# A change to a kernel

A Trainium2 kernel in Tile. Each change is traced through the code before it is run; then its result is given, and at the end why.

## The inputs

From the reference program:

~~~python
D_MODEL = 1024
BATCH = 1
SEQ = 1024
DEPTH = 1
D_MIX = D_MODEL
ATTN_HEADS = 8
ATTN_HEAD_DIM = 64
ATTN_WIDTH = ATTN_HEADS * ATTN_HEAD_DIM
MLSTM_HEADS = 4
MLSTM_HEAD_DIM = 128
MLSTM_WIDTH = MLSTM_HEADS * MLSTM_HEAD_DIM
DILATED_PATTERNS = ((128, 1), (512, 4), (2048, 16))
ATTN_BLOCK = 128
ROPE_THETA = 500000.0
ROPE_DIM = ATTN_HEAD_DIM // 4
CONV_WIDTH = 4
MLSTM_CHUNK = 64
D_FF = 4 * D_MODEL
PLE_DIM = 256
RMS_EPS = 1e-6
IN_PROJ_WIDTH = 3 * ATTN_WIDTH + 4 * MLSTM_WIDTH + 2 * MLSTM_HEADS
kernel_name = "hymba_dilated_attn_mlstm_block"
_first_inputs = setup_inputs
~~~

The reference program's inputs, by name, type and shape:

~~~text
x: float32 [1, 1024, 1024]
p: float32 [1, 1, 1024, 256]
norm_mix_g: float32 [1, 1024]
w_in: float32 [1, 1024, 3592]
conv_w: float32 [1, 4, 1024]
conv_b: float32 [1, 1024]
gate_b: float32 [1, 8]
mlstm_norm_g: float32 [1, 512]
w_out: float32 [1, 1024, 1024]
norm_mlp_g: float32 [1, 1024]
w_up: float32 [1, 1024, 4096]
w_down: float32 [1, 4096, 1024]
norm_ple_g: float32 [1, 1024]
w_ple_gate: float32 [1, 1024, 1024]
w_ple: float32 [1, 256, 1024]
final_norm_g: float32 [1024]
~~~

## The kernel

This version passes the check below. Parts that the changes do not touch are left out, as marked.

~~~python
import math
from contextlib import ExitStack
import numpy as np
import concourse.bass as bass
import concourse.tile as tile
from concourse import mybir
from concourse._compat import with_exitstack
F32 = mybir.dt.float32
F32R = mybir.dt.float32r
AF = mybir.ActivationFunctionType
ALU = mybir.AluOpType
PSUM = bass.MemoryType.PSUM
DRAM = bass.MemoryType.DRAM
P = 128
D = 1024
T = 1024
KT = D // P
CH = 512
NCH = T // CH
NB = T // P
AH, AHD = 8, 64
MH, MHD = 4, 128
FF = 4096
PLE = 256
EPS = 1e-6
THETA = 500000.0
PATTERNS = ((128, 1), (512, 4), (2048, 16))
LOW = -1.0e38
GC = 2 * MH
WT = 4 * (256 + GC)
C_GMIX, C_GMLP, C_GPLE, C_GFIN = 0, 8, 16, 24
C_CW = 32
C_CB = 64
C_MG = 72
C_GB = 76
NCOL = 80
@with_exitstack
def layer_kernel(ctx, tc, xT, wqk, wv, wvg, wmv, wmqk, wmo, wout, wup, wdown, wpg, wple, pT,
                 cols, cosT, sinT, biasT, identT, maskT, lastT, belowT, outT):
    nc = tc.nc
    V, S, G, PE = nc.vector, nc.scalar, nc.gpsimd, nc.tensor
    const = ctx.enter_context(tc.tile_pool(name="const", bufs=1))
    act = ctx.enter_context(tc.tile_pool(name="act", bufs=8))
    op = ctx.enter_context(tc.tile_pool(name="op", bufs=14))
    wp_scope = ExitStack()
    wp = wp_scope.enter_context(tc.tile_pool(name="wp", bufs=3))
    dram = ctx.enter_context(tc.tile_pool(name="dram", bufs=1, space=DRAM))
    def pair(name, dt=F32R):
        t = act.tile([P, 2, T], dt, name=name, tag="act")
        return t[:, 0], t[:, 1]
    def unit(name, dt=F32R):
        return op.tile([P, T], dt, name=name, tag="op")
    ident = const.tile([P, P], F32, name="ident")
    col = const.tile([P, NCOL], F32, name="col")
    nc.sync.dma_start(col, cols)
    ones = const.tile([P, 1], F32, name="ones")
    V.memset(ones, 1.0)
    mhalf = const.tile([P, NB], F32, name="mhalf")
    V.memset(mhalf, -0.5)
    def load_w(src, name, n=KT * P, eng=V, raw=None):
        if raw is None:
            raw = wp.tile([P, WT], F32, name=name + "_r", tag="wr", bufs=1)
        nc.sync.dma_start(raw[:, :n], src)
        hi = wp.tile([P, WT], F32R, name=name + "_h", tag="wh")
        lo = wp.tile([P, WT], F32R, name=name + "_l", tag="wl")
        S.copy(hi[:, :n], raw[:, :n])
        eng.tensor_tensor(lo[:, :n], raw[:, :n], hi.bitcast(F32)[:, :n], op=ALU.subtract)
        return hi, lo
    def split(hl, src, scale=None):
        hi, lo = hl
        if scale is None:
            S.copy(hi, src)
            V.tensor_tensor(lo, src, hi.bitcast(F32), op=ALU.subtract)
        else:
            S.activation(hi, src, AF.Copy, scale=scale)
            V.scalar_tensor_tensor(lo, src, scale, hi.bitcast(F32), op0=ALU.mult, op1=ALU.subtract)
        return hl
    def mm3(ps, wh, wl, xh, xl, start, stop, more=False):
        PE.matmul(ps, wh, xh, start=start, stop=False, skip_group_check=more)
        PE.matmul(ps, wh, xl, start=False, stop=False, skip_group_check=more)
        PE.matmul(ps, wl, xh, start=False, stop=stop, skip_group_check=more)
    def proj_chunk(pool, w, acts, evac, name, c, kt_w=P, m=P, off=0):
        wh, wl = w
        n = len(acts)
        ps = pool.tile([P, CH], F32, name=name, tag="mm")
        sl = c if isinstance(c, slice) else slice(c * CH, (c + 1) * CH)
        ps = ps[:, :sl.stop - sl.start]
        for k in range(n):
            o = off + k * kt_w
            mm3(ps[:m], wh[:, o:o + m], wl[:, o:o + m], acts[k][0][:, sl], acts[k][1][:, sl], k == 0, k == n - 1)
        evac(ps, c, sl)
    def proj(*args, **kw):
        for c in range(NCH):
            proj_chunk(*args, c=c, **kw)
    def col_sum(ps, src, off=0, start=True, stop=True, n=NB):
        for j in range(n):
            PE.matmul(ps[:, off + j:off + j + 1], src[:, j * P:(j + 1) * P], ones, start=start,
                      stop=stop and (start or j == n - 1))
    def bcast_rows(ps, c, n=NB):
        for j in range(n):
            PE.transpose(ps[:, j * P:(j + 1) * P], c[:, j:j + 1].to_broadcast([P, P]), ident)
    def rstd_cols(dst, ssum, tmp):
        V.tensor_scalar(tmp, ssum, 1.0 / D, EPS, op0=ALU.mult, op1=ALU.add)
        G.tensor_tensor(dst, tmp, mhalf, op=ALU.pow)
    mixd = dram.tile([4, P, T], F32, name="mixd")
    mixmd = dram.tile([MH - 1, P, T], F32, name="mixmd")
    qkd = dram.tile([2 * MH, P, T], F32, name="qkd")
    vd = dram.tile([2, P, NB, 256], F32, name="vd")
    KD = 6
    hd = dram.tile([KD, P, T], F32, name="hd")
    hs = dram.tile([KT, P, T], F32, name="hs")
    zd = dram.tile([FF // P // 2, P, 2, T], F32, name="zd")
    ed = dram.tile([KT // 2, P, 2, T], F32, name="ed")
    sgd = dram.tile([MH, P, T], F32, name="sgd")
    arow = dram.tile([MH, T // 256, 384], F32, name="arow")
    mix_scope = ExitStack()
    sm = mix_scope.enter_context(tc.tile_pool(name="sm", bufs=4))
    pmm = mix_scope.enter_context(tc.tile_pool(name="pmm", bufs=3, space=PSUM))
    at_scope = ExitStack()
    mp = at_scope.enter_context(tc.tile_pool(name="mp", bufs=2))
    pss = at_scope.enter_context(tc.tile_pool(name="pss", bufs=2, space=PSUM))
    pst = at_scope.enter_context(tc.tile_pool(name="pst", bufs=2, space=PSUM))
    psa = at_scope.enter_context(tc.tile_pool(name="psa", bufs=1, space=PSUM))
    rstdB = sm.tile([P, T], F32, name="rstdB", bufs=1)
    rcol = sm.tile([P, NB], F32, name="rcol", bufs=1)
    Bcol = sm.tile([P, NB, MH], F32, name="Bcol", bufs=1)
    gcol = sm.tile([P, NB, GC], F32, name="gcol", bufs=1)
    Wcol = sm.tile([P, NB, MH], F32, name="Wcol", bufs=1)
    dec = sm.tile([P, MH, NB], F32, name="dec", bufs=1)
    emm = sm.tile([P, NB, MH], F32, name="emm", bufs=1)
    ghalf = sm.tile([P, MH], F32, name="ghalf", bufs=1)
    def temp(name):
        return mp.tile([P, T], F32, name=name, tag="P", bufs=4)
    X = []
    w0 = []
    for i in range(2):
        raw = unit("wr", F32)
        w0.append([wp.tile([P, WT], F32R, name="wqk_" + t, tag="w" + t) for t in "hl"])
        for at in ((slice(0, 256), slice(256, T)) if i == 0 else (slice(0, T),)):
            nc.sync.dma_start(raw[:, at], wqk[4 * i, :, at])
            if i == 0 and at.start == 0:
                xr = unit("xr", F32)
                for c in range(NCH):
                    nc.sync.dma_start(xr[:, c * CH:(c + 1) * CH], xT[0, :, c * CH:(c + 1) * CH])
            S.copy(w0[i][0][:, at], raw[:, at])
            V.tensor_tensor(w0[i][1][:, at], raw[:, at], w0[i][0].bitcast(F32)[:, at], op=ALU.subtract)
            if i == 0 and at.start == 0:
                x0 = pair("x")
                for c in range(NCH):
                    sl = slice(c * CH, (c + 1) * CH)
                    split((x0[0][:, sl], x0[1][:, sl]), xr[:, sl], col[:, C_GMIX:C_GMIX + 1])
                X.append(x0)
    ssum = psa.tile([P, CH], F32, name="ssum", tag="a")
    acc = {}
    for k in range(KT):
        if k:
            xr = unit("xr", F32)
            nc.sync.dma_start(xr, xT[k])
            X.append(split(pair("x"), xr, col[:, C_GMIX + k:C_GMIX + k + 1]))
        S.activation(xr, xr, AF.Square)
        eng = G if k in (1, 3) else V
        if eng in acc:
            eng.tensor_tensor(acc[eng], acc[eng], xr, op=ALU.add)
        else:
            acc[eng] = xr
        if k == 5:
            V.tensor_tensor(acc[V], acc[V], acc[G], op=ALU.add)
    col_sum(ssum, acc[V])
    nc.sync.dma_start(ident, identT)
    rtmp = sm.tile([P, NB], F32, name="rtmp", bufs=1)
    rstd_cols(rcol, ssum[:, :NB], rtmp)
    for c in range(NCH):
        bps = pss.tile([P, CH], F32, name="bps", tag="s")
        bcast_rows(bps, rcol[:, c * NB // 2:(c + 1) * NB // 2], NB // 2)
        S.copy(rstdB[:, c * CH:(c + 1) * CH], bps)
    S.mul(ghalf, col[:, C_MG:C_MG + MH], 0.5)
    cosS = mp.tile([P, T], F32, name="cosS", bufs=1)
    sinS = mp.tile([P, T], F32, name="sinS", bufs=1)
    biasS = mp.tile([P, T], F32, name="biasS", bufs=1)
# ... lines 180 to 182 left out
    V.tensor_tensor(cosS, cosS, rstdB, op=ALU.mult)
    V.tensor_tensor(sinS, sinS, rstdB, op=ALU.mult)
    R = 32
    def gates():
        g0, g1, g2, g3 = [unit("g", F32) for _ in range(4)]
        gb = col[:, C_GB:C_GB + 1]
        fr, t1, m, A, ir = g1[:R], g2[:R], g2[:R], g3[:R], g0[:R]
        wide = g3[:, :NB * 2 * R].rearrange("p (b g r) -> p b g r", b=NB, g=GC)
        S.copy(wide, gcol.unsqueeze(3).to_broadcast([P, NB, GC, NB]))
        for c in range(NCH):
            sl = slice(c * CH, (c + 1) * CH)
            ps = pmm.tile([P, CH], F32, name="g", tag="mm")
# ... lines 195 to 198 left out
            S.activation(ir[:, sl], ps[:R], AF.Identity, bias=gb[:R])
        V.scalar_tensor_tensor(t1, fr, -1.0, fr, op0=ALU.mult, op1=ALU.max)
        S.activation(t1, t1, AF.Exp, scale=-1.0)
        S.activation(t1, t1, AF.Ln, bias=1.0)
        V.scalar_tensor_tensor(fr, fr, 0.0, t1, op0=ALU.min, op1=ALU.subtract)
        V.tensor_tensor_scan(m, fr, ir, 0.0, op0=ALU.add, op1=ALU.max)
        G.tensor_tensor(ir, ir, m, op=ALU.subtract)
        G.tensor_tensor(fr[:, 1:], fr[:, 1:], m[:, :T - 1], op=ALU.add)
        G.tensor_tensor(fr, fr, m, op=ALU.subtract)
        mk = unit("mk", F32)[:R]
        nc.sync.dma_start(mk, maskT)
        G.tensor_tensor(fr, fr, mk, op=ALU.mult)
        V.tensor_tensor_scan(A, mk, fr, 0.0, op0=ALU.mult, op1=ALU.add)
# ... lines 212 to 216 left out
        end = sm.tile([R, 1], F32, name="end", bufs=1)
        V.tensor_tensor_reduce(mk, mk, A, 1.0, 0.0, op0=ALU.mult, op1=ALU.add, accum_out=end)
        G.tensor_tensor(ir, ir, A, op=ALU.subtract)
        return ir, m, end
    def gate_cols(ir, m, end):
        bp = pmm.tile([P, CH], F32, name="bp", tag="mm")
        for kb in range(NB):
            PE.transpose(bp[:, kb * R:(kb + 1) * R], ir[:, kb * P:(kb + 1) * P], ident[:R, :R])
            PE.transpose(bp[:, 256 + kb * R:256 + (kb + 1) * R], m[:, kb * P:(kb + 1) * P], ident[:R, :R])
        for kb in range(NB):
            S.copy(Bcol[:, kb], bp[:, kb * R + kb:kb * R + R:NB])
        S.activation(emm, bp[:, 256:512].rearrange("p (b h k) -> p b h k", b=NB, h=MH)[:, :, :, 0],
                     AF.Exp, scale=-1.0)
        bp = pmm.tile([P, CH], F32, name="bp", tag="mm")
        PE.transpose(bp[:, :R], end.to_broadcast([R, P]), ident[:R, :R])
        S.copy(dec, bp[:, :R].rearrange("p (h k) -> p h k", h=MH))
        V.tensor_tensor(Wcol, Bcol, dec.rearrange("p h k -> p k h"), op=ALU.add)
# ... lines 234 to 236 left out
    def values(src, evac, name, cw=256, eng=G):
        w = [load_w(src[i], name, n=4 * cw, eng=eng) for i in range(2)]
        for tb in range(NB):
            ps = pmm.tile([P, CH], F32, name=name + "p", tag="mm")
            ts = slice(tb * P, (tb + 1) * P)
            for k in range(KT):
                wh, wl = w[k // 4]
                o = (k % 4) * cw
                mm3(ps[:, :cw], X[k][0][:, ts], X[k][1][:, ts], wh[:, o:o + cw], wl[:, o:o + cw],
                    k == 0, k == KT - 1)
            evac(ps, tb)
    def attn_values(hf):
        VV = [[unit("vv").rearrange("p (b c) -> p b c", c=256) for _ in range(2)] for _ in range(2)]
        def ev(ps, tb):
            r = rcol[:, tb:tb + 1]
            for i in range(2):
                src = ps[:, i * P:(i + 1) * P].rearrange("p (a c) -> p a c", a=2)
                vv = VV[i][tb // 4][:, tb % 4].rearrange("p (u c) -> p u c", c=64)
                hi, lo = vv[:, 0::3], vv[:, 1:3]
                S.activation(hi, src, AF.Copy, scale=r)
                V.scalar_tensor_tensor(lo, src, r, hi.bitcast(F32), op0=ALU.mult, op1=ALU.subtract)
            if hf:
                S.activation(gcol[:, tb], ps[:, 256:256 + GC], AF.Copy, scale=r)
# ... lines 260 to 264 left out
    def rope(ps, sl):
        q = mp.tile([P, CH], F32, name="q")
        sh = mp.tile([P, CH], F32, name="sh")
        V.stream_shuffle(sh, ps, [i ^ 8 if i < 16 else i for i in range(32)])
        V.tensor_tensor(q, ps, cosS[:, sl], op=ALU.mult)
        G.tensor_tensor(sh, sh, sinS[:, sl], op=ALU.mult)
        V.tensor_tensor(q, q, sh, op=ALU.add)
        return q
    KSC = -1.0 / math.sqrt(AHD)
    KM = 0.25 / math.sqrt(MHD)
    def project_qk(p, w=None):
        QS = [unit("qs") for _ in range(2)]
        KD = [unit("kd") for _ in range(2)]
        KL = unit("kl")
        def ev_q(ps, c, sl):
            q = rope(ps, sl)
            S.copy(QS[0][0:64, sl], q[0:64])
            S.copy(QS[1][64:128, sl], q[64:128])
            V.tensor_tensor(QS[0][64:128, sl], q[0:64], QS[0][0:64, sl].bitcast(F32), op=ALU.subtract)
            V.tensor_tensor(QS[1][0:64, sl], q[64:128], QS[1][64:128, sl].bitcast(F32), op=ALU.subtract)
        def ev_k(ps, c, sl):
            q = rope(ps, sl)
            for a in range(2):
                for b in range(2):
                    S.activation(KD[a][b * 64:(b + 1) * 64, sl], q[a * 64:(a + 1) * 64], AF.Copy, scale=KSC)
            for a in range(2):
                r = slice(a * 64, (a + 1) * 64)
                V.scalar_tensor_tensor(KL[r, sl], q[r], KSC, KD[a][r, sl].bitcast(F32),
                                       op0=ALU.mult, op1=ALU.subtract)
# ... lines 294 to 300 left out
            def keep(ps, c, sl):
                S.copy(r[:, sl], ps)
                rest.append((ev, r[:, sl], c, sl))
            proj(pmm, w[i], X, keep, "qk"[i])
        def finish():
            for ev, r, c, sl in rest:
                ev(r, c, sl)
        return (QS, KD, KL), finish
    def attention(p, VV, qk):
        QS, KD, KL = qk
        for a in range(2):
            hr = slice(a * 64, (a + 1) * 64)
            lr = slice((1 - a) * 64, (2 - a) * 64)
            for j in range(NB // 2):
                av = psa.tile([P, CH], F32, name="av", tag="a")
                probs = []
                for i in (2 * j, 2 * j + 1):
# ... lines 318 to 320 left out
                    mn = sm.tile([P, 2], F32, name="mn")
                    b0 = (NB - 1 - i) * P
                    for o in range(0, nk, CH):
                        n = min(CH, nk - o)
                        s = pss.tile([P, CH], F32, name="s", tag="s")
# ... lines 326 to 332 left out
                    den = sm.tile([P, 1], F32, name="den")
# ... lines 334 to 337 left out
                for s2 in range(j + 1):
                    part = [(u, i) for u in range(2) for i in range(2) if s2 < j or u <= i]
                    tp = pst.tile([P, CH], F32, name="tp", tag="t")
# ... lines 341 to 344 left out
                    ph = mp.tile([P, CH], F32R, name="ph", tag="ph")
                    pl = mp.tile([P, CH], F32R, name="pl", tag="pl")
# ... lines 347 to 353 left out
                o = mp.tile([P, 256], F32, name="o")
# ... lines 355 to 358 left out
    def mvalues(hf, stage):
        st = {}
        def ev(ps, tb):
            if tb % 2 == 0:
                st[0] = stage("v")[:, :CH].rearrange("p (b c) -> p b c", b=2)
            S.activation(st[0][:, tb % 2], ps[:, :256], AF.Copy, scale=rcol[:, tb:tb + 1])
            if tb % 2:
                nc.sync.dma_start(vd[hf, :, tb - 1:tb + 1], st[0])
        values(wmv[hf], ev, "mv")
    def conv_silu(ct, stage):
        w = lambda j: col[:, C_CW + ct * 4 + j:C_CW + ct * 4 + j + 1]
        prev = []
        def ev(ps, c, sl):
            x, y = stage("cx"), stage("cy")[:, :CH]
            V.tensor_tensor(x[:, 3:], ps, rstdB[:, sl], op=ALU.mult)
            if c == 0:
                V.memset(x[:, :3], 0.0)
                prev.append(x)
            else:
                V.tensor_copy(x[:, :3], prev[0][:, CH:])
            V.tensor_scalar(y, x[:, 3:], w(3), col[:, C_CB + ct:C_CB + ct + 1], op0=ALU.mult, op1=ALU.add)
            for j in (2, 1, 0):
                V.scalar_tensor_tensor(y, x[:, j:j + CH], w(j), y, op0=ALU.mult, op1=ALU.add)
            t = x[:, :CH]
            S.activation(t, y, AF.Tanh, scale=0.5)
            V.scalar_tensor_tensor(y, t, 1.0, y, op0=ALU.add, op1=ALU.mult)
            nc.sync.dma_start(qkd[ct, :, sl], y)
        proj(pmm, load_w(wmqk[ct], "wm", eng=G), X, ev, "m")
    def out_gate(h, stage):
        def ev(ps, c, sl):
            sg = stage("sg")[:, :CH]
            V.tensor_tensor(sg, ps, rstdB[:, sl], op=ALU.mult)
            S.activation(sg, sg, AF.Tanh, scale=0.5)
            V.tensor_scalar(sg, sg, 1.0, ghalf[:, h:h + 1], op0=ALU.add, op1=ALU.mult)
            nc.sync.dma_start(sgd[h, :, sl], sg)
        proj(pmm, load_w(wmo[h], "wo", eng=G), X, ev, "mo")
    def stage(name):
        return mp.tile([P, CH + 3], F32, name=name, tag="stage", bufs=3)
    qk, finish = project_qk(0, w0)
    VV = attn_values(0)
# ... lines 399 to 403 left out
    VV = attn_values(1)
# ... lines 405 to 419 left out
    psst = mix_scope.enter_context(tc.tile_pool(name="psst", bufs=2, space=PSUM, reuse_waits="tile"))
    psn = mix_scope.enter_context(tc.tile_pool(name="psn", bufs=2, space=PSUM, reuse_waits="tile"))
    psf = mix_scope.enter_context(tc.tile_pool(name="psf", bufs=1, space=PSUM, reuse_waits="tile"))
    below = sm.tile([P, P], F32, name="below", bufs=1)
    nc.sync.dma_start(below, belowT)
    sp = mix_scope.enter_context(tc.tile_pool(name="sp", bufs=4, reuse_waits="tile"))
    cp = mix_scope.enter_context(tc.tile_pool(name="cp", bufs=2, reuse_waits="tile"))
    L = 2 * P
    NS = T // L - 1
    def half(name, bufs=2):
        return cp.tile([P, CH], F32, name=name, bufs=bufs)
    def stage(name):
        return sp.tile([P, CH + 3], F32, name=name, tag="stage")
    def raw(src):
        r = unit("r", F32)
        nc.sync.dma_start(r, src)
        return r
    def load_pair(src, name):
        hl = pair(name)
        for c in range(NCH):
            sl = slice(c * CH, (c + 1) * CH)
            r = stage("in")[:, :CH]
            nc.sync.dma_start(r, src[:, sl])
            split((hl[0][:, sl], hl[1][:, sl]), r)
        return hl
    def head(h):
        r = raw(qkd[h])
        q = split((unit("mq"), unit("mq")), r)
        qw = cp.tile([P, NS, L], F32, name="qw")
        nc.sync.dma_start(qw, arow[h:h + 1, 1:, :L].to_broadcast([P, NS, L]))
        S.activation(qw, qw, AF.Exp)
        V.tensor_tensor(qw, qw, r[:, L:].rearrange("p (j l) -> p j l", l=L), op=ALU.mult)
        qx = []
        for j in range(NS):
            qx.append(split([cp.tile([P, L], F32R, name=n, bufs=4) for n in ("qwh", "qwl")], qw[:, j]))
        r = raw(qkd[MH + h])
        k = split((unit("mk"), unit("mk")), r, KM)
        kw = unit("kw", F32).rearrange("p (b c) -> p b c", c=P)
        for j in range(NS):
            kt = psst.tile([P, CH], F32, name="kt", tag="st")
# ... lines 460 to 462 left out
            V.tensor_tensor(kw[:, b:b + 2], kt[:, :L].rearrange("p (b c) -> p b c", c=P),
                            Wcol[:, b:b + 2, h:h + 1].to_broadcast([P, 2, P]), op=ALU.mult)
        vv = (unit("mv"), unit("mv"))
        vr = cp.tile([P, NB, P + 1], F32, name="vr", bufs=1)
        nc.sync.dma_start(vr[:, :, :P], vd[h // 2, :, :, (h % 2) * P:(h % 2 + 1) * P])
        V.memset(vr[:, :, P:], 1.0)
        split([v.rearrange("p (b c) -> p b c", c=P) for v in vv], vr[:, :, :P])
        st = cp.tile([P, NS, P + 1], F32, name="state")
        sx = []
        for j in range(NS):
            u = psst.tile([P, CH], F32, name="upd", tag="st")
            for b in (2 * j, 2 * j + 1):
                PE.matmul(u[:, :P + 1], kw[:, b], vr[:, b], start=b == 2 * j, stop=b != 2 * j)
            if j == 0:
                S.copy(st[:, j], u[:, :P + 1])
            else:
                V.scalar_tensor_tensor(st[:, j], st[:, j - 1], dec[:, h, 2 * j:2 * j + 1], u[:, :P + 1],
                                       op0=ALU.mult, op1=ALU.add)
            sx.append(split([cp.tile([P, P], F32R, name=n, bufs=4) for n in ("sth", "stl")], st[:, j, :P]))
        return q, k, vv, qw, qx, st, sx
    def mlstm(h, c, ops, out):
        q, k, v, qw, qx, st, sx = ops
        num = psn.tile([P, CH], F32, name="num", tag="n")
        w2 = cp.tile([P, 2, L + P], F32, name="w")
        nc.sync.dma_start(w2, arow[h:h + 1, 2 * c:2 * c + 2].to_broadcast([P, 2, L + P]))
        diag = w2.rearrange("p i (b s) -> p i b s", s=P)[:, :, 0::2]
        G.tensor_tensor(diag, diag, below.unsqueeze(1).unsqueeze(1).to_broadcast([P, 2, 2, P]), op=ALU.add)
        for i in range(2):
            for u in range(2):
# ... lines 492 to 494 left out
        for i in range(2):
# ... lines 496 to 499 left out
            sc = psst.tile([P, CH], F32, name="sc", tag="st")
# ... lines 501 to 505 left out
            ph = cp.tile([P, L + P], F32R, name="mph")
            pl = cp.tile([P, L + P], F32R, name="mpl")
            split((ph, pl), w)
            if j:
                mm3(num[:, o:o + L], *sx[j - 1], *qx[j - 1], True, False)
# ... lines 511 to 513 left out
                    j == 0 and at == 0, at > 0)
            G.tensor_tensor(w[:, P:L], w[:, P:L], w[:, L:], op=ALU.add)
            if j:
                V.scalar_tensor_tensor(w[:, :L], qw[:, j - 1], st[:, j - 1, P:P + 1], w[:, :L],
                                       op0=ALU.mult, op1=ALU.add)
        cl = slice(c * CH, (c + 1) * CH)
        sg = half("sgl")
        nc.sync.dma_start(sg, sgd[h, :, cl])
        sq = half("sq", 1)
        S.activation(sq, num, AF.Square)
        V.tensor_tensor(sg, sg, num, op=ALU.mult)
        nt = CH // P
        fb = psf.tile([P, CH], F32, name="cs", tag="f")
        col_sum(fb, sq, 0, n=nt)
        for i in range(2):
            col_sum(fb, w2[:, i], nt + 2 * i, n=2)
        c2 = sm.tile([P, 2 * nt], F32, name="c2", bufs=2)
        V.tensor_copy(c2, fb[:, :2 * nt])
        n2, dn = c2[:, :nt], c2[:, nt:]
        V.scalar_tensor_tensor(dn, dn, -1.0, dn, op0=ALU.mult, op1=ALU.max)
        V.tensor_tensor(dn, dn, emm[:, c * nt:(c + 1) * nt, h], op=ALU.max)
        V.tensor_tensor(dn, dn, dn, op=ALU.mult)
        V.tensor_scalar(n2, n2, 1.0 / MHD, None, op0=ALU.mult)
        V.scalar_tensor_tensor(n2, dn, EPS, n2, op0=ALU.mult, op1=ALU.add)
        V.tensor_scalar(n2, n2, 1e-37, None, op0=ALU.max)
        fcol = sm.tile([P, nt], F32, name="fcol", bufs=2)
        G.tensor_tensor(fcol, n2, mhalf[:, :nt], op=ALU.pow)
        fb = psf.tile([P, CH], F32, name="fb", tag="f")
        bcast_rows(fb, fcol, nt)
        V.tensor_tensor(sg, sg, fb, op=ALU.mult)
        if out is None:
            nc.sync.dma_start(mixmd[h, :, cl], sg)
        else:
            split((out[0][:, cl], out[1][:, cl]), sg)
    def out_first(k):
        if k >= KD:
            h[k] = unit("h", F32)
            nc.sync.dma_start(h[k], xT[k])
        def ev(ps, c, sl):
            if k >= KD:
                V.tensor_tensor(h[k][:, sl], h[k][:, sl], ps, op=ALU.add)
                return
            t = stage("t")[:, :CH]
            nc.sync.dma_start(t, xT[k, :, sl])
            V.tensor_tensor(t, t, ps, op=ALU.add)
            nc.sync.dma_start(hd[k, :, sl], t)
        proj(pmm, load_w(wout[k, :, :NF * P], "wo", NF * P), mixf, ev, "o")
    NF = 4
    h = {}
    late = []
    for i in range(MH):
# ... lines 565 to 572 left out
        if i == MH - 1:
            late.append(pair("mixm"))
            mixf = [load_pair(mixd[p], "mixa") for p in range(4)]
        for c in range(NCH):
            mlstm(i, c, ops, late[0] if late else None)
    for k in range(KT):
        out_first(k)
        if k in (2, 4, 5):
            late.insert(-1, load_pair(mixmd[len(late) - 1], "mixm"))
    def add_to(k):
        def ev(ps, c, sl):
            V.tensor_tensor(h[k][:, sl], h[k][:, sl], ps, op=ALU.add)
        return ev
    mix_scope.close()
    wp_scope.close()
    with ExitStack() as tail:
        zp = tail.enter_context(tc.tile_pool(name="zp", bufs=2, reuse_waits="tile"))
        wta, wtb, wtc = [tail.enter_context(tc.tile_pool(name="wt" + n, bufs=2, reuse_waits="tile"))
                         for n in "abc"]
        pmm = tail.enter_context(tc.tile_pool(name="pmm2", bufs=8, space=PSUM, reuse_waits="tile"))
        def ztile(name, dt=F32):
            return zp.tile([P, 2, T], dt, name=name, tag="z", bufs=3)
        def small(name):
            return zp.tile([P, CH], F32, name=name, tag="t", bufs=6)
        def acc_tile(name):
            return pmm.tile([P, CH], F32, name=name, tag="mm")
        def wtile(name, n, tag):
            pool = wta if tag == "wa" else wtb
            return [pool.tile([P, n, L], F32R, name=name + i, tag=tag + i) for i in "hl"]
        def load_t(src, name, n=KT * P, hl=None):
            raw = wtc.tile([P, 8 * L], F32, name=name + "_r", tag="wc")
            nc.sync.dma_start(raw[:, :n], src)
            hl = hl or [t.rearrange("p a b -> p (a b)") for t in wtile(name, 4, "wb")]
            return split([t[:, :n] for t in hl], raw[:, :n])
        OPS = ("b11", "t1", "t2", "b22", "t3", "b21", "t4")
        WI = dict(b11=0, t1=1, t2=2, b21=3, t4=4, t3=5, b22=6)
        BANK = dict(b11="x", t1="z", t2="x", b22="z", t3="x", b21="y", t4="x")
        def load_blocks(src, name):
            raw = wtc.tile([P, 8, L], F32, name=name + "_r", tag="wc", bufs=2)
            nc.sync.dma_start(raw[:, :4], src)
            G.tensor_tensor(raw[:, 4:7:2], raw[:, 2:3].to_broadcast([P, 2, L]), raw[:, 1:4:2], op=ALU.subtract)
            G.tensor_tensor(raw[:, 5], raw[:, 3], raw[:, 4], op=ALU.subtract)
            G.tensor_tensor(raw[:, 7], raw[:, 0], raw[:, 5], op=ALU.subtract)
            wa = split(wtile(name, 3, "wa"), raw[:, 3:6])
            wb = wtile(name, 4, "wb")
            split([t.rearrange("p (a b) l -> p a (b l)", b=2) for t in wb],
                  raw.rearrange("p (a b) l -> p a (b l)", b=2)[:, 0::3])
            return wa, wb
        def products(w, x, evac, name):
            bank = {}
            n = len(w)
            for key in OPS:
                b = BANK[key]
                fresh = b not in bank
                if fresh:
                    bank[b] = acc_tile(name)
                for i in range(n):
                    for u in range(2):
                        j = WI[key]
                        wh, wl = [t[:, j - 3 * (j >= 3), u * P:(u + 1) * P] for t in w[i][j >= 3]]
                        xs = slice(u * CH, (u + 1) * CH)
                        xh, xl = x[i][key]
                        mm3(bank[b], wh, wl, xh[:, xs], xl[:, xs],
                            fresh and i == 0 and u == 0, i == n - 1 and u == 1, not fresh)
                evac(key, bank[b])
        def operands(src, new, temp):
            ts = {k: temp("t") for k in ("t1", "t3", "t2", "t4")}
            c0, c1 = slice(0, CH), slice(CH, T)
            for key, i0, s0, i1, s1, o in (("t1", 0, c1, 0, c0, ALU.subtract), ("t2", 1, c1, "t1", None, ALU.add),
                                           ("t3", 0, c1, 1, c1, ALU.add), ("t4", 1, c0, "t2", None, ALU.subtract)):
                for u in range(2):
                    us = slice(u * CH, (u + 1) * CH)
                    in1 = ts[i1][:, us] if s1 is None else src[u][i1][:, s1]
                    G.tensor_tensor(ts[key][:, us], src[u][i0][:, s0], in1, op=o)
            x = {}
            for key in OPS:
                hl = x[key] = new()
                if key in ts:
                    split(hl, ts[key])
                    continue
                i, at = dict(b11=(0, c0), b21=(1, c0), b22=(1, c1))[key]
                for u in range(2):
                    us = slice(u * CH, (u + 1) * CH)
                    split((hl[0][:, us], hl[1][:, us]), src[u][i][:, at])
            return x
        def ssq(state, src, eng=V):
            if state is None:
                state = act.tile([P, 2, T], F32, name="state", tag="act")
                S.activation(state[:, 0], src, AF.Square)
                return state
            sq = ztile("sq")[:, 0]
            S.activation(sq, src, AF.Square)
            eng.tensor_tensor(state[:, 0], state[:, 0], sq, op=ALU.add)
            return state
        def rstd_rows(state):
            rB = state[:, 1]
            cs = acc_tile("cs2")
            col_sum(cs, state[:, 0])
            a = zp.tile([P, NB], F32, name="ra", tag="ra")
            b = zp.tile([P, NB], F32, name="rb", tag="rb")
            rstd_cols(b, cs[:, :NB], a)
            for c in range(NCH):
                bp = acc_tile("bp2")
                bcast_rows(bp, b[:, c * NB // 2:(c + 1) * NB // 2], NB // 2)
                S.copy(rB[:, c * CH:(c + 1) * CH], bp)
            return rB
        state = None
        for k in range(KT):
            w = load_t(wout[k, :, NF * P:], "wo", (KT - NF) * P)
            if k < KD:
                h[k] = unit("h", F32)
                nc.sync.dma_start(h[k], hd[k])
            proj(pmm, w, late, add_to(k), "o")
            nc.sync.dma_start(hs[k], h[k])
            state = ssq(state, h[k])
        pr = ztile("pr")
        nc.sync.dma_start(pr, pT.rearrange("k p t -> p k t"))
        pp = [split(pair("pp"), pr[:, k]) for k in range(PLE // P)]
        wpl = [load_t(wple[k], "wpl") for k in range(2)]
        rB = rstd_rows(state)
        for k2 in range(KT // 2):
            e = ztile("emb")
            for i in range(2):
                k = 2 * k2 + i
                def ev(ps, c, sl):
                    S.copy(e[:, i, sl], ps)
                proj(pmm, wpl[k // 4], pp, ev, "pl", off=(k % 4) * 2 * P)
            nc.sync.dma_start(ed[k2], e)
        for k in range(KT):
            V.scalar_tensor_tensor(h[k], h[k], col[:, C_GMLP + k:C_GMLP + k + 1], rB, op0=ALU.mult, op1=ALU.mult)
        count = [0]
        def operand():
            count[0] += 1
            return pair("x") if count[0] <= 8 else (unit("x"), unit("x"))
        X = []
        for i in range(2):
            X.append(operands([(h[4 * i], h[4 * i + 1]), (h[4 * i + 2], h[4 * i + 3])], operand,
                              lambda n: unit(n, F32)))
        for f in range(FF // P // 2):
            z = ztile("zz")
            tmp = {}
            def ev(key, ps):
                if key in ("b11", "t1", "t2"):
                    tmp[key] = small("tmp")
                    S.copy(tmp[key], ps)
                elif key == "t4":
                    S.activation(z[:, 1, :CH], ps, AF.Relu)
                else:
                    i, c, t = dict(b22=(0, 1, "t2"), t3=(1, 1, "t1"), b21=(0, 0, "b11"))[key]
                    V.tensor_tensor(z[:, i, c * CH:(c + 1) * CH], tmp[t], ps, op=ALU.add)
            products([load_blocks(wup[f, i], "wu") for i in range(2)], X, ev, "u")
            V.scalar_tensor_tensor(z, z, 0.0, z, op0=ALU.max, op1=ALU.mult)
            nc.sync.dma_start(zd[f], z)
        NG = FF // P // 4
        state, hp = None, []
        count[0] = 0
        def operand():
            count[0] += 1
            return pair("y") if count[0] % 9 else (unit("y"), unit("y"))
        for g in range(NG):
            src = []
            for u in range(2):
                z = ztile("zr")
                nc.sync.dma_start(z, zd[2 * g + u])
                src.append((z[:, 0], z[:, 1]))
            Y = operands(src, operand, lambda n: unit(n, F32))
            if g == 0:
                h = [unit("h", F32) for _ in range(KT)]
                for k in range(KT):
                    nc.sync.dma_start(h[k], hs[k])
            for o in range(KT // 2):
                def ev(key, ps):
                    i, c = dict(b11=(0, 0), t1=(1, 1), t2=(0, 1), b22=(0, 1), t3=(1, 1), b21=(0, 0), t4=(1, 0))[key]
                    to = h[2 * o + i][:, c * CH:(c + 1) * CH]
                    V.tensor_tensor(to, to, ps, op=ALU.add)
                products([load_blocks(wdown[g, o], "wd")], [Y], ev, "d")
                if g == NG - 1:
                    for k in (2 * o, 2 * o + 1):
                        state = ssq(state, h[k], G if o < 3 else V)
                        hp.append(split((unit("hp"), unit("hp")) if k in (2, 3) else pair("hp"),
                                        h[k], col[:, C_GPLE + k:C_GPLE + k + 1]))
        rB = rstd_rows(state)
        emb = {}
        fin = []
        def embed(w, k, sl):
            n = sl.stop - sl.start
            def ev(ps, c, sl):
                ga = small("ga")[:, :n]
                V.tensor_tensor(ga, ps, rB[:, sl], op=ALU.mult)
                S.activation(ga, ga, AF.Tanh, scale=0.5)
                V.scalar_tensor_tensor(ga, ga, 1.0, emb[k][:, sl], op0=ALU.add, op1=ALU.mult)
                V.scalar_tensor_tensor(h[k][:, sl], ga, 0.5, h[k][:, sl], op0=ALU.mult, op1=ALU.add)
            proj_chunk(pmm, w, hp, ev, "pg", sl)
            if k == 0:
                if not fin:
                    fin.append(unit("fin", F32))
                S.activation(fin[0][:, sl], h[k][:, sl], AF.Square)
            else:
                sq = small("sq3")[:, :n]
                S.activation(sq, h[k][:, sl], AF.Square)
                V.tensor_tensor(fin[0][:, sl], fin[0][:, sl], sq, op=ALU.add)
        def final(sl):
            n = sl.stop - sl.start
            nt = n // P
            cs = acc_tile("cs3")
            col_sum(cs, fin[0][:, sl], n=nt)
            a = zp.tile([P, nt], F32, name="ra3", tag="ra")
            b = zp.tile([P, nt], F32, name="rb3", tag="rb")
            V.tensor_scalar(a, cs[:, :nt], 1.0 / D, EPS, op0=ALU.mult, op1=ALU.add)
            G.tensor_tensor(b, a, mhalf[:, :nt], op=ALU.pow)
            bp = acc_tile("bp3")
            bcast_rows(bp, b, nt)
            for k in range(KT):
                if k % 4 == 0:
                    o4 = ztile("out").rearrange("p a (b t) -> p (a b) t", b=2)
                o = o4[:, k % 4, :n]
                V.scalar_tensor_tensor(o, h[k][:, sl], col[:, C_GFIN + k:C_GFIN + k + 1], bp[:, :n],
                                       op0=ALU.mult, op1=ALU.mult)
                nc.sync.dma_start(outT[k, :, sl], o)
        LATE = 3
        ws = {}
        def fetch(k):
            if k % 2 == 0:
                e = ztile("e")
                nc.sync.dma_start(e, ed[k // 2])
                emb[k], emb[k + 1] = e[:, 0], e[:, 1]
            ws[k] = load_t(wpg[k], "wpg", hl=pair("wpg") if k == KT - 1 else None)
        for k in range(KT - LATE):
            fetch(k)
            for c in range(NCH):
                embed(ws[k], k, slice(c * CH, (c + 1) * CH))
        for k in range(KT - LATE, KT):
            fetch(k)
        before = None
        for sl in (slice(0, CH), slice(CH, CH + 256), slice(CH + 256, T)):
            for k in range(KT - LATE, KT):
                embed(ws[k], k, sl)
            if before is not None:
                final(before)
            before = sl
        final(before)
def _tables():
    half = AHD // 4 // 2
    inv = np.power(np.float32(THETA), -np.arange(half, dtype=np.float32) / np.float32(half))
    ang = (np.arange(T, dtype=np.float32)[:, None] * inv[None]).astype(np.float32)
    c, s = np.cos(ang).T, np.sin(ang).T
    cosT = np.ones((P, T), np.float32)
    sinT = np.zeros((P, T), np.float32)
    for a in (0, 64):
        cosT[a:a + half], cosT[a + half:a + 2 * half] = c, c
        sinT[a:a + half], sinT[a + half:a + 2 * half] = -s, s
    dist = np.arange(P)[:, None] + (NB - 1) * P - np.arange(T)[None]
    mult = np.zeros(dist.shape)
    for w, d in PATTERNS:
# ... lines 827 to 829 left out
    bias = -bias
    mask = (np.arange(T)[None] >= (np.arange(32) % NB)[:, None] * P).astype(np.float32)
    last = (np.arange(T)[None] == (np.arange(32) % NB // 2)[:, None] * 2 * P + 2 * P - 1).astype(np.float32)
    return cosT, sinT, bias.astype(np.float32), np.eye(P, dtype=np.float32), mask, last
def kernel(**inputs):
# ... lines 835 to 837 left out
    def tiles(w):
        k, n = w.shape
        return w.reshape(k // P, P, n // P, P).transpose(2, 1, 0, 3).reshape(n // P, P, k)
    def vtiles(w):
        return w.reshape(2, 4, P, 2, 256).transpose(3, 0, 2, 1, 4).reshape(2, 2, P, T)
    def vec(v):
        return v.reshape(-1, P).T
# ... lines 845 to 872 left out
    args = [nc.dram_tensor(n, v.shape, mybir.dt.from_np(v.dtype), kind="ExternalInput").ap()
            for n, v in arrays.items()]
    args.append(nc.dram_tensor("outT", (KT, P, T), F32, kind="ExternalOutput").ap())
# ... lines 876 to 881 left out
~~~

## The check

Each version is built for the chip and then run in the instruction-level simulator with its race detector on. The run must end, and the outputs must be finite and agree with the reference within bounds. A version can fail by a data race, a semaphore race, a deadlock, NaN or inf, wrong values, a read of memory that it has not written, or a refusal by the build. The simulator fills memory that was never written with NaN and refuses most reads of bytes that still belong to an earlier tile. Tile gives a tile its slot at its first write; tiles of one tag take their slots in the order in which the code first writes them, while other ready work may be reordered; a deadlock over slots is found when the kernel is built.

## Change 1, to the kernel above

~~~diff
--- before.py
+++ after.py
@@ -57,6 +57,10 @@
     V.memset(ones, 1.0)
     mhalf = const.tile([P, NB], F32, name="mhalf")
     V.memset(mhalf, -0.5)
+    half = const.tile([P, NB], F32, name="half")
+    V.memset(half, 0.5)
+    scol = const.tile([P, NB], F32, name="scol")
+    srec = const.tile([P, NB], F32, name="srec")
     def load_w(src, name, n=KT * P, eng=V, raw=None):
         if raw is None:
             raw = wp.tile([P, WT], F32, name=name + "_r", tag="wr", bufs=1)
@@ -79,10 +83,10 @@
         PE.matmul(ps, wh, xh, start=start, stop=False, skip_group_check=more)
         PE.matmul(ps, wh, xl, start=False, stop=False, skip_group_check=more)
         PE.matmul(ps, wl, xh, start=False, stop=stop, skip_group_check=more)
-    def proj_chunk(pool, w, acts, evac, name, c, kt_w=P, m=P, off=0):
+    def proj_chunk(pool, w, acts, evac, name, c, kt_w=P, m=P, off=0, **bufs):
         wh, wl = w
         n = len(acts)
-        ps = pool.tile([P, CH], F32, name=name, tag="mm")
+        ps = pool.tile([P, CH], F32, name=name, tag="mm", **bufs)
         sl = c if isinstance(c, slice) else slice(c * CH, (c + 1) * CH)
         ps = ps[:, :sl.stop - sl.start]
         for k in range(n):
@@ -169,6 +173,9 @@
     nc.sync.dma_start(ident, identT)
     rtmp = sm.tile([P, NB], F32, name="rtmp", bufs=1)
     rstd_cols(rcol, ssum[:, :NB], rtmp)
+    V.tensor_scalar(scol, ssum[:, :NB], 1.0 / D, 1.0, op0=ALU.mult, op1=ALU.add)
+    G.tensor_tensor(srec, scol, half, op=ALU.pow)
+    G.tensor_tensor(scol, scol, mhalf, op=ALU.pow)
     for c in range(NCH):
         bps = pss.tile([P, CH], F32, name="bps", tag="s")
         bcast_rows(bps, rcol[:, c * NB // 2:(c + 1) * NB // 2], NB // 2)
@@ -426,7 +433,7 @@
     cp = mix_scope.enter_context(tc.tile_pool(name="cp", bufs=2, reuse_waits="tile"))
     L = 2 * P
     NS = T // L - 1
-    def half(name, bufs=2):
+    def chunk(name, bufs=2):
         return cp.tile([P, CH], F32, name=name, bufs=bufs)
     def stage(name):
         return sp.tile([P, CH + 3], F32, name=name, tag="stage")
@@ -517,9 +524,9 @@
                 V.scalar_tensor_tensor(w[:, :L], qw[:, j - 1], st[:, j - 1, P:P + 1], w[:, :L],
                                        op0=ALU.mult, op1=ALU.add)
         cl = slice(c * CH, (c + 1) * CH)
-        sg = half("sgl")
+        sg = chunk("sgl")
         nc.sync.dma_start(sg, sgd[h, :, cl])
-        sq = half("sq", 1)
+        sq = chunk("sq", 1)
         S.activation(sq, num, AF.Square)
         V.tensor_tensor(sg, sg, num, op=ALU.mult)
         nt = CH // P
@@ -589,13 +596,13 @@
         zp = tail.enter_context(tc.tile_pool(name="zp", bufs=2, reuse_waits="tile"))
         wta, wtb, wtc = [tail.enter_context(tc.tile_pool(name="wt" + n, bufs=2, reuse_waits="tile"))
                          for n in "abc"]
-        pmm = tail.enter_context(tc.tile_pool(name="pmm2", bufs=8, space=PSUM, reuse_waits="tile"))
+        pmm = tail.enter_context(tc.tile_pool(name="pmm2", bufs=6, space=PSUM, reuse_waits="tile"))
         def ztile(name, dt=F32):
             return zp.tile([P, 2, T], dt, name=name, tag="z", bufs=3)
         def small(name):
             return zp.tile([P, CH], F32, name=name, tag="t", bufs=6)
-        def acc_tile(name):
-            return pmm.tile([P, CH], F32, name=name, tag="mm")
+        def acc_tile(name, tag="mm"):
+            return pmm.tile([P, CH], F32, name=name, tag=tag, bufs=6 if tag == "mm" else 2)
         def wtile(name, n, tag):
             pool = wta if tag == "wa" else wtb
             return [pool.tile([P, n, L], F32R, name=name + i, tag=tag + i) for i in "hl"]
@@ -664,18 +671,31 @@
             S.activation(sq, src, AF.Square)
             eng.tensor_tensor(state[:, 0], state[:, 0], sq, op=ALU.add)
             return state
-        def rstd_rows(state):
-            rB = state[:, 1]
-            cs = acc_tile("cs2")
+        def rows(dst, c):
+            for j in range(NCH):
+                bp = acc_tile("bp2", "x")
+                bcast_rows(bp, c[:, j * NB // 2:(j + 1) * NB // 2], NB // 2)
+                S.copy(dst[:, j * CH:(j + 1) * CH], bp)
+        def rstd_rows(state, times=None):
+            cs = acc_tile("cs2", "x")
             col_sum(cs, state[:, 0])
             a = zp.tile([P, NB], F32, name="ra", tag="ra")
             b = zp.tile([P, NB], F32, name="rb", tag="rb")
             rstd_cols(b, cs[:, :NB], a)
-            for c in range(NCH):
-                bp = acc_tile("bp2")
-                bcast_rows(bp, b[:, c * NB // 2:(c + 1) * NB // 2], NB // 2)
-                S.copy(rB[:, c * CH:(c + 1) * CH], bp)
-            return rB
+            if times is not None:
+                G.tensor_tensor(b, b, times, op=ALU.mult)
+            rows(state[:, 1], b)
+            return state[:, 1]
+        pr = ztile("pr")
+        nc.sync.dma_start(pr, pT.rearrange("k p t -> p k t"))
+        pp = [split(pair("pp"), pr[:, k]) for k in range(PLE // P)]
+        scale = act.tile([P, T], F32, name="scale", tag="act")
+        rows(scale, scol)
+        count = [0]
+        def operand():
+            count[0] += 1
+            return pair("x") if count[0] <= 8 else (unit("x"), unit("x"))
+        X = []
         state = None
         for k in range(KT):
             w = load_t(wout[k, :, NF * P:], "wo", (KT - NF) * P)
@@ -685,11 +705,11 @@
             proj(pmm, w, late, add_to(k), "o")
             nc.sync.dma_start(hs[k], h[k])
             state = ssq(state, h[k])
-        pr = ztile("pr")
-        nc.sync.dma_start(pr, pT.rearrange("k p t -> p k t"))
-        pp = [split(pair("pp"), pr[:, k]) for k in range(PLE // P)]
+            V.scalar_tensor_tensor(h[k], h[k], col[:, C_GMLP + k:C_GMLP + k + 1], scale, op0=ALU.mult, op1=ALU.mult)
+            if k % 4 == 3:
+                X.append(operands([(h[k - 3], h[k - 2]), (h[k - 1], h[k])], operand, lambda n: unit(n, F32)))
         wpl = [load_t(wple[k], "wpl") for k in range(2)]
-        rB = rstd_rows(state)
+        rB = rstd_rows(state, srec)
         for k2 in range(KT // 2):
             e = ztile("emb")
             for i in range(2):
@@ -698,16 +718,6 @@
                     S.copy(e[:, i, sl], ps)
                 proj(pmm, wpl[k // 4], pp, ev, "pl", off=(k % 4) * 2 * P)
             nc.sync.dma_start(ed[k2], e)
-        for k in range(KT):
-            V.scalar_tensor_tensor(h[k], h[k], col[:, C_GMLP + k:C_GMLP + k + 1], rB, op0=ALU.mult, op1=ALU.mult)
-        count = [0]
-        def operand():
-            count[0] += 1
-            return pair("x") if count[0] <= 8 else (unit("x"), unit("x"))
-        X = []
-        for i in range(2):
-            X.append(operands([(h[4 * i], h[4 * i + 1]), (h[4 * i + 2], h[4 * i + 3])], operand,
-                              lambda n: unit(n, F32)))
         for f in range(FF // P // 2):
             z = ztile("zz")
             tmp = {}
@@ -716,12 +726,13 @@
                     tmp[key] = small("tmp")
                     S.copy(tmp[key], ps)
                 elif key == "t4":
-                    S.activation(z[:, 1, :CH], ps, AF.Relu)
+                    S.copy(z[:, 1, :CH], ps)
                 else:
                     i, c, t = dict(b22=(0, 1, "t2"), t3=(1, 1, "t1"), b21=(0, 0, "b11"))[key]
                     V.tensor_tensor(z[:, i, c * CH:(c + 1) * CH], tmp[t], ps, op=ALU.add)
             products([load_blocks(wup[f, i], "wu") for i in range(2)], X, ev, "u")
-            V.scalar_tensor_tensor(z, z, 0.0, z, op0=ALU.max, op1=ALU.mult)
+            V.scalar_tensor_tensor(z, z, 0.0, rB.unsqueeze(1).to_broadcast([P, 2, T]), op0=ALU.max, op1=ALU.mult)
+            S.activation(z, z, AF.Square)
             nc.sync.dma_start(zd[f], z)
         NG = FF // P // 4
         state, hp = None, []
@@ -774,13 +785,13 @@
         def final(sl):
             n = sl.stop - sl.start
             nt = n // P
-            cs = acc_tile("cs3")
+            cs = acc_tile("cs3", "x")
             col_sum(cs, fin[0][:, sl], n=nt)
             a = zp.tile([P, nt], F32, name="ra3", tag="ra")
             b = zp.tile([P, nt], F32, name="rb3", tag="rb")
             V.tensor_scalar(a, cs[:, :nt], 1.0 / D, EPS, op0=ALU.mult, op1=ALU.add)
             G.tensor_tensor(b, a, mhalf[:, :nt], op=ALU.pow)
-            bp = acc_tile("bp3")
+            bp = acc_tile("bp3", "x")
             bcast_rows(bp, b, nt)
             for k in range(KT):
                 if k % 4 == 0:
~~~

### Trace

1. Hunks, in order.
   - Const pool: `half`, `scol`, `srec`, each `[P, NB]` F32.
   - `proj_chunk` takes `**bufs` and forwards it to `pool.tile`.
   - After `rstd_cols(rcol, ...)`: one V op reads `ssum`, then two G `pow` ops.
   - The function `half` becomes `chunk`, with its two printed calls.
   - `pmm2` goes to bufs=6; `acc_tile` has tag "mm" with 6 buffers and any other tag with 2.
   - `rows` is new; `rstd_rows` gains `times` and uses tag "x".
   - `pr`, `pp`, `count`, `operand` and `X` move ahead of the tail output projection, and `scale` (tag "act") is new there.
   - Inside that k loop: `h[k]` is scaled by `scale`, and `operands` runs at k=3 and k=7.
   - `rB = rstd_rows(state, srec)`; the old h scaling and X block are removed.
   - Up loop: t4 is copied without Relu, z is multiplied by `rB`, then squared.
   - `final` takes `cs3` and `bp3` from tag "x".

2. Small tiles. Each new const is 8*4 = 32 bytes per partition, 96 in all, so growth is negligible. `V.memset(half, 0.5)` writes all 8 columns. `scol` and `srec` are fully written by `V.tensor_scalar` and the first `pow`. The second `pow` overwrites `scol` in place after `srec` has read it; both run on G, each core on its own 16 partitions, and Tile tracks the dependency. The G operands are all in SBUF; `ssum` in PSUM is read by V, which is legal.

3. Does the tile `half` clash with the function? The later `def` is renamed `chunk`, and both printed calls follow. The `half` in `_tables` is local to another function. The G line reads the tile before any other binding, so this closes.

4. PSUM. Tag "mm" has 6 buffers and tag "x" has 2, each tile `[P, 512]` F32 = 2 KiB = one bank. That is 8 banks, exactly the 8 the Trainium skill's PSUM page gives. `mix_scope.close()` precedes the pool. In `products`, three banks (x, y, z) are live per call, so six hold two calls. `proj_chunk` with empty `**bufs` takes the pool's 6, matching `acc_tile`. The count fits.

5. Arithmetic. `scol` = (ms+1)^-0.5, `srec` = (ms+1)^0.5, where ms comes from the input's squares. Operands carry h*g*scol, and `rB` carries rstd(h)*srec, so the product over the linear up projection restores h*g*rstd. `rB` is positive, so max(z,0)*rB equals relu of the scaled value, and Square gives the squared relu. The old form was relu(z)*z. For t4 the missing Relu is covered by the max. `nc.sync.dma_start(hs[k], h[k])` and `ssq` are written before the scaling, so both see unscaled h. Values agree.

6. `rB.unsqueeze(1).to_broadcast([P, 2, T])` is the in1 of a V op, with a zero-step middle dim and SBUF operands. Partitions stay in dim 0. Legal.

7. Tag "act": 8 slots, who holds them on entry to the tail? During the output projection `mixf` holds 4 pairs and `late` 1; three inserts bring `late` to 4, total 8. After the last `out_first`, `mixf` frees 4. New order of first writes: pp0, pp1, `scale`, then `state` at k=0. That fills 4+2+1+1 = 8. No problem yet.

8. Can `operands` at k=3 go on? Its first `pair("x")` needs a ninth slot. `late` is still read by `proj(pmm, w, late, add_to(k), "o")` for k=4..7. Is that itself a cycle? Tag "op" at that point: h6, h7, h0..h3 = 6, plus four temps = 10, then h4, h5 = 12, within 14. Those loads and projections need no x tile, so they can be reordered ahead while the x writes wait. After k=7, `late` frees 4 slots, giving x1 to x4. The scaling of h7 also ends `scale`, giving x5. The `pp` pair is read only by the "pl" projections, which write PSUM, `e` and `ed` and need no x, so they too can run early and free two: x6 and x7. This point alone is not proved a cycle.

9. Can x8 get a slot? `operand` returns `pair("x")` for count 1 to 8: seven from the first `operands` call, one (b11) from the second. The remaining six are unit pairs on tag "op", 12 of 14 slots. By step 8, seven act slots hold x1..x7 and the eighth holds `state`. What releases `state`?

10. Readers of `state`: `return state[:, 1]` is `rB`, and the up loop reads it in `V.scalar_tensor_tensor(z, z, 0.0, rB.unsqueeze(1)...)` for every f, 0 through 15. In the passing code the last reader was the h scaling before X, so the slot was free for x8: 8 x pairs in 8 slots. Now the last reader is at f=15.

11. Does that reader depend on x8? At f=0 `products(..., X, ev, "u")` loops `for i in range(n)` with n=2, and key b11 at i=1 reads `X[1]["b11"]`, which is x8. Bank x of b11 is evacuated into `tmp`, then b21 adds it into z, then V multiplies by `rB`. So z at f=0 needs x8, x8 needs a slot, the slot of `state` needs z at f=15.

12. Could an x pair free instead? x1..x7 are the X[0] operands, read by all sixteen `products` calls. At f=0 the evacuation of b11 already waits on x8, and f=15 needs x8 as well, so no x1..x7 reaches its last read. `late`, `pp` and `scale` are already counted as freed. Nine live tiles against `bufs=8`, on every order. `act` was opened with bufs=8 and the diff leaves it. The cycle stands.

13. Remaining places. `fin`, `cs3`, `bp3` use two "x" banks, one each per `final`. `ra`/`rb` rotate over 2 buffers, and G reads `b` with `srec` already written. The down loop's first `pair("y")` tiles come after the up loop, so they do not alter the count. The left-out lines of `head`, `mlstm`, `attention` and others do not touch tail act slots.

14. Weighing. PSUM, arithmetic and names hold. The slot count of tag "act" fails on every schedule: eight x pairs plus the `state` tile carrying `rB` must be live together in eight slots. The build is expected to find a deadlock over slots before any value is computed.

Verdict before the run: it deadlocks (chance of passing: 3 in 100).

### Result

The version deadlocked.

~~~text
DeadlockException: Deadlock detected!
Tile wuh_6901 (needed by I-6903, InstTensorCopy from kernel.py::76) is waiting for a slot of tag 'wah' of pool 'wta' (bufs=2); all of that tag's slots are held by wuh_6774, wuh_6787.
Tile x_6561 (needed by I-6562, InstTensorCopy from kernel.py::76) is waiting for a slot of tag 'act' of pool 'act' (bufs=8); all of that tag's slots are held by state_6224, x_6362, x_6367, x_6370, x_6373, x_6378, x_6381, x_6386.
Tile wuh_6905 (needed by I-6907, InstTensorCopy from kernel.py::76) is waiting for a slot of tag 'wbh' of pool 'wtb' (bufs=2); all of that tag's slots are held by wuh_6778, wuh_6791.
Tile x_6585 (needed by I-6587, InstTensorTensor from kernel.py::77) is waiting for a slot of tag 'op' of pool 'op' (bufs=14); all of that tag's slots are held by h_6071, h_6107, h_6395, h_6436, t_6552, x_6566, x_6567, x_6570, x_6571, x_6574, x_6575, x_6580, x_6581, x_6584.
Tile wu_r_7023 (needed by I-7024, InstDMACopy from kernel.py::619) is waiting for a slot of tag 'wc' of pool 'wtc' (bufs=2); all of that tag's slots are held by wu_r_6896, wu_r_6909.
If the tiles on a line above must be live at the same time, raise bufs= for their tag or give some of them another tag.
  line 887, in kernel: with tile.TileContext(nc, schedule_with_timeline_sim=True) as tc:
~~~

## Trying a fix

Steps 9 to 12 found this fault. In the `act` line, `x_6561` is `X[1]["b11"]`, the eight holders are `state_6224` and seven `x` pairs, and `rB` is a view of that `state`. The repair must move `rB` off `act`; `op` has two spare slots once `X` is complete.

~~~diff
--- before.py
+++ after.py
@@ -685,6 +685,7 @@
             if times is not None:
                 G.tensor_tensor(b, b, times, op=ALU.mult)
-            rows(state[:, 1], b)
-            return state[:, 1]
+            rB = state[:, 1] if times is None else unit("rB", F32)
+            rows(rB, b)
+            return rB
         pr = ztile("pr")
         nc.sync.dma_start(pr, pT.rearrange("k p t -> p k t"))
~~~

With `rB` in `op`, `state` ends at `col_sum`, so the eighth pair gets its slot. In `op` the second `operands` call peaks at 13 of 14, counting two `h`, temps and units; `rB` is first written after those units, making 12 + 1. No SBUF is added, and the second `rstd_rows` keeps its place in `state`. The risk is a cycle in the down loop's first temps, but they only wait for `X` and `rB` to end. Chance of passing: 88 in 100.

The patched version passed the check.

The run confirms that `rB` in `op` ends the cycle; it was not run on a chip. The patch cures the fault and gives up one spare `op` slot during the up loop. "must move `rB` off `act`" is too strong: moving an x pair out would also lower the count. "peaks at 13 of 14" holds only if b11 is written early; the message shows 14 held. "only wait for `X` and `rB`" is false: one of the 14 `op` slots is spare in the up loop, so the first temp can take it before either ends, and all the temps need data loaded from `zd`.

## Why change 1 failed

Tiles that are live together must fit the `bufs` of their tag; the message states this rule and the counts come from the code. The original kernel also kept `rB` in `state[:, 1]`, but its last reader there was the h scaling, before `X` was built, so the slot came free for the last x pair.

On a chip. The build stops while the instructions are being ordered, so no program exists and nothing reaches a chip.

The trace in hindsight. Steps 9 to 12 decided it, and the message confirms their count. It also settles the doubt left at the end of step 8.

Step 13 is false at "`fin`, `cs3`, `bp3` use two "x" banks": `fin` is `unit("fin", F32)`, an SBUF tile of tag `op`, and only `cs3` and `bp3` use tag "x". Step 13 also rested on left-out lines in saying that those of `head`, `mlstm` and `attention` do not touch tail `act` slots. The verdict did not depend on either.

The trace named no second fault, and the patched version showed none in the check.

To carry over. When a change makes the last read of a tile later, recount every tile of that tag that must be live with it up to that read, including a result kept in half of an older tile. Then check that some holder's last reader does not itself need the waiting tile.
